# A change to a kernel

A Trainium2 kernel in raw Bass. Each change is traced through the code before it is run; then its result is given, and at the end why.

## The reference

~~~python
import math
import jax, jax.numpy as jnp
from jax import lax
import numpy as np
D_MODEL = 1024
BATCH = 1
SEQ = 512
DEPTH = 2
CHUNK = 64
N_MIXERS = 2
N_A = (DEPTH + 1) // 2
N_B = DEPTH // 2
N_HEADS_A = 16
HEAD_DIM_A = D_MODEL // N_HEADS_A
Q_BLOCK = 128
D_RNN = D_MODEL
N_BLOCKS_B = 8
BLOCK_B = D_RNN // N_BLOCKS_B
CONV_B = 4
LRU_C = 8.0
D_FF = 2816
CONV_F = 3
D_PLE = 256
LN_EPS = 1e-5
ALPHA = (2.0 * DEPTH) ** 0.25
BETA = (8.0 * DEPTH) ** -0.25
kernel_name = "fox_rglru_deepnorm_convffn_hybrid"
def layer_norm(x, g, b):
    xf = x.astype(jnp.float32)
    mu = jnp.mean(xf, axis=-1, keepdims=True)
    xc = xf - mu
    var = jnp.mean(xc * xc, axis=-1, keepdims=True)
    y = xc * lax.rsqrt(var + LN_EPS) * g.astype(jnp.float32) + b.astype(jnp.float32)
    return y.astype(x.dtype)
def causal_dwconv(x, w, b):
    k, c = w.shape
    y = lax.conv_general_dilated(
        x, w[:, None, :].astype(x.dtype), window_strides=(1,), padding=[(k - 1, 0)],
        dimension_numbers=("NWC", "WIO", "NWC"), feature_group_count=c)
    return y + b.astype(x.dtype)
def forgetting_attention(x, w_in, b_f, w_out):
    bsz, s, _ = x.shape
    h, dh = N_HEADS_A, HEAD_DIM_A
    proj = x @ w_in
    q, k, v, fg = jnp.split(proj, [D_MODEL, 2 * D_MODEL, 3 * D_MODEL], axis=-1)
    q = q.reshape(bsz, s, h, dh).transpose(0, 2, 1, 3)
    k = k.reshape(bsz, s, h, dh).transpose(0, 2, 1, 3)
    v = v.reshape(bsz, s, h, dh).transpose(0, 2, 1, 3)
    log_f = jax.nn.log_sigmoid((fg + b_f).astype(jnp.float32))
    c = jnp.cumsum(log_f, axis=1).transpose(0, 2, 1)
    n_blk = s // Q_BLOCK
    qb = q.reshape(bsz, h, n_blk, Q_BLOCK, dh).transpose(2, 0, 1, 3, 4)
    cb = c.reshape(bsz, h, n_blk, Q_BLOCK).transpose(2, 0, 1, 3)
    pos_k = jnp.arange(s)
    scale = 1.0 / math.sqrt(dh)
    def one_block(args):
        q_i, c_i, i = args
        logits = jnp.einsum("bhqd,bhkd->bhqk", q_i, k).astype(jnp.float32) * scale
        logits = logits + c_i[..., None] - c[:, :, None, :]
        pos_q = i * Q_BLOCK + jnp.arange(Q_BLOCK)
        mask = pos_k[None, :] <= pos_q[:, None]
        logits = jnp.where(mask, logits, -jnp.inf)
        probs = jax.nn.softmax(logits, axis=-1)
        return jnp.einsum("bhqk,bhkd->bhqd", probs.astype(v.dtype), v)
    o = lax.map(one_block, (qb, cb, jnp.arange(n_blk)))
    o = o.transpose(1, 0, 3, 2, 4).reshape(bsz, s, D_MODEL)
    return o @ w_out
def rglru_block(x, w_in, conv_w, conv_b, w_a, b_a, w_i, b_i, lam, w_out):
    bsz, s, _ = x.shape
    proj = x @ w_in
    xb, gb = jnp.split(proj, [D_RNN], axis=-1)
    xb = causal_dwconv(xb, conv_w, conv_b)
    xh = xb.reshape(bsz, s, N_BLOCKS_B, BLOCK_B)
    r = jax.nn.sigmoid(jnp.einsum("bsnc,ncd->bsnd", xh, w_a) + b_a).reshape(bsz, s, D_RNN)
    ig = jax.nn.sigmoid(jnp.einsum("bsnc,ncd->bsnd", xh, w_i) + b_i).reshape(bsz, s, D_RNN)
    log_a = -LRU_C * r.astype(jnp.float32) * jax.nn.softplus(-lam.astype(jnp.float32))
    a = jnp.exp(log_a)
    mult = jnp.sqrt(-jnp.expm1(2.0 * log_a))
    u = mult * (ig * xb).astype(jnp.float32)
    def combine(left, right):
        a1, b1 = left
        a2, b2 = right
        return a1 * a2, a2 * b1 + b2
    _, hseq = lax.associative_scan(combine, (a, u), axis=1)
    y = hseq.astype(x.dtype) * jax.nn.gelu(gb)
    return y @ w_out
def conv_ffn(x, w_up, conv_w, conv_b, w_down):
    hdn = x @ w_up
    hdn = causal_dwconv(hdn, conv_w, conv_b)
    val, gate = jnp.split(hdn, [D_FF], axis=-1)
    return (jax.nn.gelu(gate) * val) @ w_down
def setup_inputs(seed: int = 0) -> dict:
    key = jax.random.key(seed)
    ks = jax.random.split(key, 32)
    f32 = jnp.float32
    nrm = lambda k, shape, sc: jax.random.normal(k, shape, f32) * sc
    x = nrm(ks[0], (BATCH, SEQ, D_MODEL), 1.0)
    p = nrm(ks[1], (DEPTH, BATCH, SEQ, D_PLE), 1.0)
    col_scale = jnp.concatenate([
        jnp.ones((2 * D_MODEL,), f32),
        jnp.full((D_MODEL,), BETA, f32),
        jnp.full((N_HEADS_A,), 0.1, f32)])
    a_w_in = nrm(ks[2], (N_A, D_MODEL, 3 * D_MODEL + N_HEADS_A), D_MODEL ** -0.5) * col_scale
    a_b_f = jnp.linspace(1.0, 6.0, N_HEADS_A, dtype=f32)[None, :] + nrm(ks[3], (N_A, N_HEADS_A), 0.1)
    a_w_out = nrm(ks[4], (N_A, D_MODEL, D_MODEL), D_MODEL ** -0.5 * BETA)
    b_w_in = nrm(ks[5], (N_B, D_MODEL, 2 * D_RNN), D_MODEL ** -0.5)
    b_conv_w = nrm(ks[6], (N_B, CONV_B, D_RNN), CONV_B ** -0.5)
    b_conv_b = nrm(ks[7], (N_B, D_RNN), 0.02)
    b_w_a = nrm(ks[8], (N_B, N_BLOCKS_B, BLOCK_B, BLOCK_B), BLOCK_B ** -0.5)
    b_b_a = nrm(ks[9], (N_B, N_BLOCKS_B, BLOCK_B), 0.02)
    b_w_i = nrm(ks[10], (N_B, N_BLOCKS_B, BLOCK_B, BLOCK_B), BLOCK_B ** -0.5)
    b_b_i = nrm(ks[11], (N_B, N_BLOCKS_B, BLOCK_B), 0.02)
    a_pow_c = jax.random.uniform(ks[12], (N_B, D_RNN), f32, 0.9, 0.999)
    a_base = a_pow_c ** (1.0 / LRU_C)
    b_lam = jnp.log(a_base) - jnp.log1p(-a_base)
    b_w_out = nrm(ks[13], (N_B, D_RNN, D_MODEL), D_RNN ** -0.5 * BETA)
    f_w_up = nrm(ks[14], (DEPTH, D_MODEL, 2 * D_FF), D_MODEL ** -0.5)
    f_conv_w = nrm(ks[15], (DEPTH, CONV_F, 2 * D_FF), CONV_F ** -0.5)
    f_conv_b = nrm(ks[16], (DEPTH, 2 * D_FF), 0.02)
    f_w_down = nrm(ks[17], (DEPTH, D_FF, D_MODEL), D_FF ** -0.5 * BETA)
    ln1_g = 1.0 + nrm(ks[18], (DEPTH, D_MODEL), 0.02)
    ln1_b = nrm(ks[19], (DEPTH, D_MODEL), 0.02)
    ln2_g = 1.0 + nrm(ks[20], (DEPTH, D_MODEL), 0.02)
    ln2_b = nrm(ks[21], (DEPTH, D_MODEL), 0.02)
    ple_w = nrm(ks[22], (DEPTH, D_PLE, D_MODEL), D_PLE ** -0.5 * BETA)
    ple_gate_w = nrm(ks[23], (DEPTH, D_MODEL, D_MODEL), D_MODEL ** -0.5)
    ple_gate_b = nrm(ks[24], (DEPTH, D_MODEL), 0.02)
    return {"x": x, "p": p,
            "a_w_in": a_w_in, "a_b_f": a_b_f, "a_w_out": a_w_out,
            "b_w_in": b_w_in, "b_conv_w": b_conv_w, "b_conv_b": b_conv_b,
            "b_w_a": b_w_a, "b_b_a": b_b_a, "b_w_i": b_w_i, "b_b_i": b_b_i,
            "b_lam": b_lam, "b_w_out": b_w_out,
            "f_w_up": f_w_up, "f_conv_w": f_conv_w, "f_conv_b": f_conv_b, "f_w_down": f_w_down,
            "ln1_g": ln1_g, "ln1_b": ln1_b, "ln2_g": ln2_g, "ln2_b": ln2_b,
            "ple_w": ple_w, "ple_gate_w": ple_gate_w, "ple_gate_b": ple_gate_b}
def reference(x, p, a_w_in, a_b_f, a_w_out,
              b_w_in, b_conv_w, b_conv_b, b_w_a, b_b_a, b_w_i, b_b_i, b_lam, b_w_out,
              f_w_up, f_conv_w, f_conv_b, f_w_down,
              ln1_g, ln1_b, ln2_g, ln2_b,
              ple_w, ple_gate_w, ple_gate_b):
    for i in range(DEPTH):
        j = i // N_MIXERS
        if i % N_MIXERS == 0:
            m = forgetting_attention(x, a_w_in[j], a_b_f[j], a_w_out[j])
        else:
            m = rglru_block(x, b_w_in[j], b_conv_w[j], b_conv_b[j], b_w_a[j], b_b_a[j],
                            b_w_i[j], b_b_i[j], b_lam[j], b_w_out[j])
        x = layer_norm(ALPHA * x + m, ln1_g[i], ln1_b[i])
        ff = conv_ffn(x, f_w_up[i], f_conv_w[i], f_conv_b[i], f_w_down[i])
        x = layer_norm(ALPHA * x + ff, ln2_g[i], ln2_b[i])
        gate = jax.nn.sigmoid(x @ ple_gate_w[i] + ple_gate_b[i])
        x = x + gate * (p[i] @ ple_w[i])
    return x
_drawn_inputs = setup_inputs
def setup_inputs(seed=0):
    import zlib
    import numpy as np
    out = dict(_drawn_inputs(seed))
    spreads = {}
    factors = {'b_conv_b': 2.724, 'b_b_a': 64.0, 'b_b_i': 52.981, 'f_conv_b': 6.27, 'ple_gate_b': 8.0}
    for name, (base, spread) in spreads.items():
        noise = np.random.default_rng([zlib.crc32(name.encode()), seed]).standard_normal(out[name].shape)
        drawn = base * np.exp(spread * noise) if base else spread * noise
        out[name] = __import__('jax').numpy.asarray(drawn.astype(out[name].dtype))
    for name, factor in factors.items():
        out[name] = (out[name] * factor).astype(out[name].dtype)
    return out
~~~

## The kernel

This version passes the check below. Parts that the changes do not touch are left out, as marked.

~~~python
from contextlib import ExitStack
import concourse.bass as bass
from concourse import mybir
F32 = mybir.dt.float32
F32R = mybir.dt.float32r
BF16 = mybir.dt.bfloat16
ALU = mybir.AluOpType
ACT = mybir.ActivationFunctionType
AX_X = mybir.AxisListType.X
P = 128
SEQ = 512
D_MODEL = 1024
DEPTH = 2
HEADS = 16
HEAD_DIM = D_MODEL // HEADS
# ... lines 16 to 19 left out
LN_EPS = 1e-5
ALPHA = (2.0 * DEPTH) ** 0.25
KT = D_MODEL // P
FT = D_FF // P
PAIRS = HEADS // 2
QT = SEQ // P
UNIT = KT * P
TOGETHER = 5
OUT_TOGETHER = (5, 7)
SHIFT_TILES = 3
SLOTS = 4
# ... lines 31 to 36 stand in the diff
def _columns():
    at = 0
    for layer in range(DEPTH):
        for name, n in (("ln1_g", KT), ("ln1_b", KT), ("ln2_g", KT), ("ln2_b", KT), ("gate_b", KT),
                        ("conv", 2 * FT * (CONV_F + 1))):
            COLS[name, layer] = at
# ... lines 43 to 47 left out
N_COLS = _columns()
# ... lines 49 to 61 left out
def plan():
    whole = [UNIT]
    down = [8 * P, 7 * P, 7 * P]
# ... lines 65 to 73 left out
        before, at = list(filled), first
# ... lines 75 to 83 left out
def hybrid_trunk_kernel(nc, xT, pT, w_square, w_down, w_forget, b_forget, w_lru, columns, outT):
    phases = plan()
    with ExitStack() as ctx:
        def sem(name):
            return ctx.enter_context(nc.semaphore(name))
# ... lines 89 to 91 left out
        at = [start]
        def place(name, shape, dt, where=None):
            n = 4 if dt != BF16 else 2
            for k in shape[1:]:
                n *= k
            n = (n + 63) // 64 * 64
            where = at if where is None else where
            t = nc.alloc_sbuf_tensor_at(name, shape, dt, offset=where[0])
            where[0] += n
            assert where[0] <= start + size, name
            return t
        x = place("x", [P, KT, SEQ], F32)
        x_hi_at = at[0]
        x_hi = place("x_hi", [P, KT, SEQ], F32R)
# ... lines 106 to 108 left out
        w_lo = place("w_lo", [P, SLOTS, UNIT], F32R)
        cols = place("cols", [P, N_COLS], F32)
        mean_of = place("mean_of", [P, P], F32)
        ident = place("ident", [P, P], F32)
        ident_bf = place("ident_bf", [P, P], BF16)
# ... lines 114 to 126 stand in the diff
        a = [tmp_at]
        p_hi = place("p_hi", [P, 2, SEQ], F32R, a)
        p_lo = place("p_lo", [P, 2, SEQ], F32R, a)
        shared = at[0]
        a = [shared]
# ... lines 132 to 140 left out
        v_tok = place("v_tok", [P, QT, P], F32, a)
        tri = QT * (QT + 1) // 2 * P
# ... lines 143 to 167 left out
        banks = [ctx.enter_context(nc.psum_tensor(f"bank{n}", [P, SEQ], F32)) for n in range(8)]
        c_dram = nc.dram_tensor("forget_rows", (HEADS, SEQ), F32, kind="Internal").ap()
        unit_loaded = [sem(f"unit_loaded{s}") for s in range(SLOTS)]
        unit_split = sem("unit_split")
        unit_used = sem("unit_used")
        inputs_loaded = sem("inputs_loaded")
        consts_set = sem("consts_set")
        x_hi_ready, x_lo_ready = sem("x_hi_ready"), sem("x_lo_ready")
        mix_hi_ready, mix_lo_ready = sem("mix_hi_ready"), sem("mix_lo_ready")
        fg_done, fg_abs, fg_exp, fg_rows = sem("fg_done"), sem("fg_abs"), sem("fg_exp"), sem("fg_rows")
        fg_stored, row_loaded = sem("fg_stored"), sem("row_loaded")
        q_read, kv_read = sem("q_read"), sem("kv_read")
        vt_done, vt_read = sem("vt_done"), sem("vt_read")
        s_done, max_ready, exp_ready, probs_ready = (sem("s_done"), sem("max_ready"), sem("exp_ready"),
                                                     sem("probs_ready"))
# ... lines 183 to 193 stand in the diff
        p_loaded, p_hi_ready, p_lo_ready, gated, emb_added = (
            sem(n) for n in ("p_loaded", "p_hi_ready", "p_lo_ready", "gated", "emb_added"))
        lru_w_loaded = [sem(f"lru_w_loaded{n}") for n in range(2)]
        lam_exp, lam_abs = sem("lam_exp"), sem("lam_abs")
        rg_first, rg_conv, rg_gates, rg_sig, rg_sqrt, rg_gelu, rg_y = (
            sem(n) for n in ("rg_first", "rg_conv", "rg_gates", "rg_sig", "rg_sqrt", "rg_gelu", "rg_y"))
        rg_x_read, rg_g_read, emb_done = sem("rg_x_read"), sem("rg_g_read"), sem("emb_done")
        stored = sem("stored")
# ... lines 202 to 209 left out
        def _(sp):
            sp.dma_start(x[:], xT).then_inc(inputs_loaded, 16)
            sp.dma_start(cols[:], columns).then_inc(inputs_loaded, 16)
# ... lines 213 to 215 left out
            for name, ph in phases.items():
                base = square_first[0]
                n = len(ph.slots)
                with sp.Fori(0, ph.iters) as i:
                    for r, s in enumerate(ph.slots):
                        sp.wait_ge(unit_split, ph.slot_free(i, r))
                        w = ph.widths[r]
                        if name.startswith("down"):
                            c = tail(ph.widths, r)
                            src = w_down[bass.ds(i * (n // 3) + (int(name[-1]) * KT + r // 3), 1), :, c:c + w]
                        else:
                            src = w_square[bass.ds(i * n + (base + r), 1), :, :]
                        sp.dma_start(stage[:, s, 0:w],
                                     src.rearrange("a p n -> (a p) n")).then_inc(unit_loaded[s], 16)
# ... lines 230 to 234 left out
                if not name.startswith("down"):
                    square_first[0] += ph.iters * n
            for m in range(KT):
                sp.wait_ge(emb_added, 4 + KT + m + 1)
                sp.dma_start(outT[m], x[:, m, :]).then_inc(stored, 16)
            sp.wait_ge(stored, 16 * KT)
        @block.gpsimd
        def _(pool):
            pool.sem_inc(unit_split, SLOTS)
# ... lines 244 to 249 stand in the diff
            pool.drain()
            pool.memset(q_ext[HEAD_DIM:HEAD_DIM + 1, :, :], 1.0)
            pool.drain()
            for m in (ident, ident_bf):
                pool.affine_select(out=m[:], in_=m[:], compare_op=ALU.is_equal, fill=0.0, base=0,
# ... lines 255 to 258 left out
            pool.sem_inc(consts_set, 1)
            for ph in phases.values():
                with pool.Fori(0, ph.iters) as i:
                    for r, s in enumerate(ph.slots):
                        w = ph.widths[r]
                        pool.wait_ge(unit_loaded[s], ph.fills(i, r) * 16)
                        pool.wait_ge(unit_used, ph.slot_free(i, r))
                        pool.tensor_tensor(waiter[:], waiter[:], waiter[:], ALU.mult)
# ... lines 267 to 269 left out
                        pool.tensor_tensor(w_lo[:, s, 0:w], stage[:, s, 0:w], w_hi[:, s, 0:w].bitcast(F32),
                                           ALU.subtract).then_inc(unit_split, 1)
        @block.tensor
        def _(pe):
            pe.sem_inc(unit_used, SLOTS)
            def unit_ready(ph, i, r):
                pe.wait_ge(unit_split, ph.done(i, r))
# ... lines 277 to 280 left out
            def whole_tile(ph, i, r, bank, hi, lo, beside={}):
                unit_ready(ph, i, r)
                for k in range(KT):
                    if k - 1 in beside:
                        beside[k - 1]()
                    mm = three(banks[bank][:], ph.slots[r], k * P, hi[:, k, :], lo[:, k, :], k == 0, k == KT - 1)
                mm.then_inc(unit_used, 1)
# ... lines 288 to 299 stand in the diff
                mm = pe.matmul(banks[0][0:HEADS, :], wf[:, k, :], x[:, k, :], start=(k == 0), stop=(k == KT - 1))
            mm.then_inc(fg_done, 1)
            qkv = phases["qkv"]
            S_AT = [(3, 384), (4, 0), (3, 0), (2, 0)]
            def project(j, r, bank, beside={}):
                whole_tile(qkv, j, r, bank, x_hi, x_lo, beside)
            def scores(j, h):
# ... lines 307 to 311 left out
                for t in (3, 2, 0, 1):
                    bank, c = S_AT[t]
                    w = (t + 1) * P
                    pe.matmul(banks[bank][:, c:c + w], q_ext[0:HEAD_DIM + 1, h, t * P:(t + 1) * P],
                              k_ext[0:HEAD_DIM + 1, h, 0:w], start=True, stop=False, skip_group_check=True)
                    mm = pe.matmul(banks[bank][:, c + w - P:c + w], ident_bf[:], mask_bf[:], start=False,
                                   stop=True, skip_group_check=True)
                mm.then_inc(s_done, 1)
            PT_AT = [(5, 0), (6, 0), (5, 0), (5, 256)]
            def turn_probs(j, h, step):
# ... lines 322 to 324 left out
                for kt in ((0,), (1,), (2, 3))[step]:
                    bank, c = PT_AT[kt]
                    for t in range(kt, QT):
                        a0 = (t * (t + 1) // 2 + kt) * P
                        mm = pe.transpose(banks[bank][:, c + (t - kt) * P:c + (t - kt + 1) * P],
                                          probs[:, h, a0:a0 + P], ident[:])
                mm.then_inc(pt_done, 1)
            def sum_values(j, h, tiles):
                if h == 0 and tiles[0] == 0:
                    pe.wait_ge(vt_read, j + 1)
                for kt in tiles:
                    w, c0 = (QT - kt) * P, sum(QT - t for t in range(kt)) * P
                    pe.wait_ge(pt_read, j * 6 + (h * 3 + min(kt, 2) + 2))
                    mm = pe.matmul(banks[7][h * HEAD_DIM:(h + 1) * HEAD_DIM, kt * P:SEQ],
                                   v_tok[:, kt, h * HEAD_DIM:(h + 1) * HEAD_DIM], probs_t[:, c0:c0 + w],
                                   start=(kt == 0), stop=(kt == QT - 1), skip_group_check=True)
                if tiles[-1] == QT - 1:
                    mm.then_inc(pv_done, 1)
            def turn_values(j):
                pe.wait_ge(kv_read, j * 2 + 2)
                pe.wait_ge(o_read, j + 1)
                for t in range(QT):
                    mm = pe.transpose(banks[7][:, t * P:(t + 1) * P], v_chan[:, t * P:(t + 1) * P], ident[:])
                mm.then_inc(vt_done, 1)
            def head(j, h, at):
# ... lines 350 to 352 left out
                beside = {}
# ... lines 354 to 370 left out
            EARLY_OUT = [(k, r) for r in range(3) for k in range(KT - 1)]
            def early_out(r, beside):
                unit_ready(phases["out0"], 0, r)
                for k, _ in EARLY_OUT[:KT - 1]:
# ... lines 375 to 378 left out
                    if k in beside:
                        beside[k]()
            scores(PAIRS - 1, 0)
            pe.wait_ge(kv_read, PAIRS * 2)
            early_out(0, {TURN_AT: lambda: turn_values(PAIRS - 1)})
            scores(PAIRS - 1, 1)
# ... lines 385 to 391 stand in the diff
                    pe.wait_ge(tile_read[name], r + 1)
                steps = [(k, r) for k in range(together) for r in range(4)]
                steps += [(k, r) for r in range(4) for k in range(together, KT)]
                steps = [step for step in steps if step not in started]
                waited = set()
                for k, r in steps:
                    if k == 0 and bank_free is not None:
                        bank_free(r)
                    if k not in waited:
                        waited.add(k)
                        pe.wait_ge(ready, count + k + 1)
                    mm = three(banks[r][:], ph.slots[r], k * P, hi[:, k, :], lo[:, k, :], k == 0, k == KT - 1)
                    if k == KT - 1:
                        mm.then_inc(unit_used, 1)
                if between is not None:
                    between()
# ... lines 408 to 415 stand in the diff
                for part in range(3):
                    r = half * 3 + part
                    unit_ready(ph, i, r)
                    for c in range(ph.widths[r] // P):
                        if k >= FT - 4:
                            pe.wait_ge(h_lo_ready, layer * FT + 2 + k + 1)
                        mm = three(banks[half][:], ph.slots[r], c * P, h_hi[:, k, :], h_lo[:, k, :],
# ... lines 423 to 428 stand in the diff
                        down_tile(name, layer, i, half)
            def ple_tiles(name, layer, a, b):
                ph = phases[name]
                for m in range(a, b):
                    r, c = m // 4, m % 4
                    if c == 0:
                        unit_ready(ph, 0, r)
                    pe.wait_ge(p_lo_ready, (layer + 1) * 2)
                    if m >= 4:
                        pe.wait_ge(tile_read[name], m - 3)
                    for k in range(2):
                        mm = three(banks[2 + m % 4][:], ph.slots[r], (c * 2 + k) * P, p_hi[:, k, :], p_lo[:, k, :],
                                   k == 0, k == 1)
                    mm.then_inc(emb_done, 1)
                    if c == 3:
                        pe.wait_ge(emb_done, layer * KT + m + 1)
                        pe.sem_inc(unit_used, 1)
                if b == KT:
# ... lines 447 to 465 stand in the diff
            rest_of_layer(0)
            rg = phases["rg"]
            pe.sem_inc(rg_gates, 2)
            def rg_gate_products(i, half):
                pe.wait_ge(rg_conv, i * 2 + (half + 1))
# ... lines 471 to 475 left out
            def rg_round(i, first):
                for r in range(4):
# ... lines 478 to 482 left out
                    whole_tile(rg, i, r, r, next_hi, next_lo,
# ... lines 484 to 493 left out
        def _(dve):
            def log1p_twice(q, e, den, q2, acc):
                dve.tensor_scalar(den, e, 2.0, None, ALU.add)
                dve.drain()
                dve.reciprocal(q2, den)
                dve.drain()
                dve.tensor_tensor(q, e, q2, ALU.mult)
                dve.drain()
                dve.tensor_tensor(q2, q, q, ALU.mult)
                dve.drain()
                dve.tensor_scalar(acc, q2, LOG1P_TERMS[-1], None, ALU.mult)
                dve.drain()
                for c in LOG1P_TERMS[-2:0:-1]:
                    dve.scalar_tensor_tensor(acc, acc, c, q2, ALU.add, ALU.mult)
                    dve.drain()
                dve.scalar_tensor_tensor(acc, acc, LOG1P_TERMS[0], q, ALU.add, ALU.mult)
                dve.drain()
            def norm_tile(n, m):
                xm = x[:, m, :]
# ... lines 513 to 533 stand in the diff
                        dve.wait_ge(x_hi_ready, (x_round[0] * KT) + m)
                        dve.tensor_tensor(x_lo[:, m - 1, :], x[:, m - 1, :], x_hi[:, m - 1, :].bitcast(F32),
                                          ALU.subtract).then_inc(x_lo_ready, 1)
                    dve.drain()
                x_round[0] += 1
            x_round = [0]
            def residual_phase(name, n, per_round, units):
                ph = phases[name]
                def residual(i, r, add_from, add_to):
                    dve.wait_ge(unit_used, ph.done(i, (r + 1) * units - 1))
                    xm = x[:, bass.ds(i * per_round + r, 1), :].rearrange("p a n -> p (a n)") \
                        if not isinstance(i, int) else x[:, i * per_round + r, :]
                    dve.scalar_tensor_tensor(xm, xm, ALPHA, banks[r][:], ALU.mult,
                                             ALU.add).then_inc(tile_read[name], 1)
                    dve.drain()
                    if add_from is not None:
                        dve.tensor_tensor(add_to, add_from, xm, ALU.add)
                def add_square(m, first):
                    dve.wait_ge(square_done, n * KT + m + 1)
                    if first:
                        dve.tensor_copy(squares[:], dist[:, 0, :])
                    else:
                        dve.tensor_tensor(squares[:], squares[:], dist[:, m % 2, :], ALU.add)
                    dve.drain()
                tiles = [(m // per_round, m % per_round) for m in range(KT)]
                residual(*tiles[0], None, None)
                residual(*tiles[1], x[:, 0, :], part_total[:])
                residual(*tiles[2], part_total[:], part_total[:])
                dve.drain()
                dve.sem_inc(part_sum, 1)
# ... lines 564 to 579 stand in the diff
                dve.tensor_tensor(x_lo[:, m, :], x[:, m, :], x_hi[:, m, :].bitcast(F32),
                                  ALU.subtract).then_inc(x_lo_ready, 1)
            x_round[0] = 1
            dve.wait_ge(fg_done, 1)
            z, e, r0, r1 = (fg[:, n, :] for n in range(4))
            dve.tensor_scalar(z, banks[0][0:HEADS, :], bf[:, 0:1], None, ALU.add)
            dve.drain()
            dve.scalar_tensor_tensor(e, z, -1.0, z, ALU.mult, ALU.max).then_inc(fg_abs, 1)
            dve.wait_ge(fg_exp, 1)
            log1p_twice(r0, e, r1, r1, total[0:HEADS, :])
            dve.tensor_scalar(z, z, -1.0, 0.0, ALU.mult, ALU.max)
            dve.memset(r0, 1.0)
            dve.drain()
            dve.scalar_tensor_tensor(e, total[0:HEADS, :], 2.0, z, ALU.mult, ALU.add)
            dve.drain()
            dve.tensor_tensor_scan(r1, r0, e, 0.0, ALU.mult, ALU.add).then_inc(fg_rows, 1)
            def queries(j):
# ... lines 597 to 602 left out
                dve.sem_inc(q_read, 1)
# ... lines 604 to 609 left out
            def normalise(j, h):
# ... lines 611 to 618 left out
                dve.sem_inc(probs_ready, 1)
            def mixed(j):
                dve.wait_ge(mix_hi_ready, j + 1)
                lo = mix_lo[:, bass.ds(j, 1), :].rearrange("p a n -> p (a n)")
                hi = mix_hi[:, bass.ds(j, 1), :].rearrange("p a n -> p (a n)")
                dve.tensor_tensor(lo, banks[7][:], hi.bitcast(F32), ALU.subtract)
                dve.drain()
                dve.sem_inc(mix_lo_ready, 1)
                dve.sem_inc(o_read, 1)
            dve.sem_inc(o_read, 1)
# ... lines 629 to 633 left out
            dve.sem_inc(q_read, 1)
# ... lines 635 to 647 left out
            def conv_ffn(layer):
                name = f"up{layer}"
                base = COLS["conv", layer]
                with dve.Fori(0, FT // 2) as i:
                    for half in range(2):
                        for part in (1, 0):
# ... lines 654 to 656 left out
                            dve.wait_ge(conv_first, layer * 2 * FT + i * 4 + (half * 2 + (2 - part)))
# ... lines 658 to 660 left out
                            dve.scalar_tensor_tensor(t[:, 2:SEQ], banks[r][:, 0:SEQ - 2], cols[:, bass.ds(c, 1)],
                                                     t[:, 2:SEQ], ALU.mult, ALU.add).then_inc(conv_done, 1)
# ... lines 663 to 669 left out
                        lo = h_lo[:, bass.ds(i * 2 + half, 1), :].rearrange("p a n -> p (a n)")
                        hi = h_hi[:, bass.ds(i * 2 + half, 1), :].rearrange("p a n -> p (a n)")
# ... lines 672 to 678 left out
            def gate(layer):
                last = layer == DEPTH - 1
                with dve.Fori(0, 2) as i:
                    for r in range(4):
# ... lines 683 to 690 left out
                        if not last:
                            for m in next_tiles(r):
                                dve.wait_ge(x_hi_ready, i * 4 + (x_round[0] * KT + m + 1))
                                dve.tensor_tensor(one(next_lo, i * 4 + m), one(x, i * 4 + m),
                                                  one(next_hi, i * 4 + m).bitcast(F32),
                                                  ALU.subtract).then_inc(x_lo_ready, 1)
                x_round[0] += not last
            def rest_of_layer(layer):
                residual_phase(f"out{layer}", 2 * layer, 4, 1)
                dve.sem_inc(tile_read[f"up{layer}"], 4)
                layer_norm(2 * layer, layer, "ln1_g")
                dve.sem_inc(tile_read[f"down{layer}"], 2)
# ... lines 703 to 712 left out
            dve.tensor_tensor(le, lz, cols[:, c:c + KT], ALU.max).then_inc(lam_abs, 1)
# ... lines 714 to 719 left out
            dve.tensor_scalar(lz, lam4[:, 5, :], -2.0, None, ALU.mult).then_inc(lam_abs, 1)
            dve.sem_inc(h_lo_ready, 2)
            dve.sem_inc(emb_added, 4)
            for layer in range(DEPTH):
                dve.sem_inc(tile_read[f"out{layer}"], 4)
            rest_of_layer(0)
            dve.sem_inc(rg_x_read, 2)
            def rg_convolve(i, half):
# ... lines 728 to 734 left out
                dve.sem_inc(rg_x_read, 1)
                dve.sem_inc(rg_conv, 1)
# ... lines 737 to 747 left out
            def rg_output(i, half):
                dve.wait_ge(rg_gelu, i * 2 + (half + 1))
                dve.tensor_tensor(state[:, half, :], state[:, half, :], gelu_g[:, half, :],
                                  ALU.mult).then_inc(rg_y, 1)
            def rg_low(i, half):
                dve.wait_ge(mix_hi_ready, i * 2 + (half + 1 + KT))
                m = i * 2 + half
                dve.tensor_tensor(one(mix_lo, m), state[:, half, :], one(mix_hi, m).bitcast(F32),
                                  ALU.subtract).then_inc(mix_lo_ready, 1)
# ... lines 757 to 762 left out
        def _(act):
            x_round = [0]
            def norm_squares(n):
                act.wait_ge(shift_done, n + 1)
                act.copy(shift[:], banks[6][:]).then_inc(shift_ready, 1)
                for m in range(KT):
                    act.wait_ge(dist_ready, n * KT + m + 1)
# ... lines 770 to 782 stand in the diff
            for m in range(KT):
                act.copy(x_hi[:, m, :], x[:, m, :]).then_inc(x_hi_ready, 1)
            act.wait_ge(fg_abs, 1)
            act.activation(fg[:, 1, :], fg[:, 1, :], ACT.Exp, scale=-1.0).then_inc(fg_exp, 1)
            act.wait_ge(fg_rows, 1)
            act.dma_start(c_dram, fg[:, 3, :]).then_inc(fg_stored, 16)
            act.wait_ge(fg_stored, 16)
            def keys(j, scored):
# ... lines 791 to 795 left out
                for h in range(2):
                    act.copy(k_ext[0:HEAD_DIM, h, :], banks[1][h * HEAD_DIM:(h + 1) * HEAD_DIM, :])
                act.drain()
                act.sem_inc(kv_read, 1)
            def values(j, turned):
# ... lines 801 to 803 left out
                act.copy(v_chan[:], banks[0][:]).then_inc(kv_read, 1)
            def token_values(j):
                act.wait_ge(vt_done, j + 1)
                act.copy(v_tok[:].rearrange("p t c -> p (t c)"), banks[7][:]).then_inc(vt_read, 1)
            def exponentials(j, h, weighed):
                if weighed:
                    act.wait_ge(pt_done, j * 6 - (3 - h * 3))
                for n, (t, (bank, c)) in enumerate(((3, (2, 0)), (2, (3, 0)), (0, (3, 384)), (1, (4, 0)))):
                    act.wait_ge(max_ready, j * 8 + (h * 4 + max(n + 1, 3 if n in (1, 2) else 0)))
                    a0, w = t * (t + 1) // 2 * P, (t + 1) * P
                    act.activation(probs[:, h, a0:a0 + w], banks[bank][:, c:c + w], ACT.Exp,
                                   bias=stat[:, h, t:t + 1], accum_out=stat[:, h, 4 + t:5 + t])
                    act.drain()
                    act.sem_inc(exp_ready, 1)
            def turned_probs(j, h, weighed):
                for step, (bank, a0, w) in enumerate(((5, 0, 512), (6, 512, 384), (5, 896, 384))):
# ... lines 820 to 822 left out
                    act.copy(probs_t[:, a0:a0 + w], banks[bank][:, 0:w]).then_inc(pt_read, 1)
# ... lines 824 to 838 left out
            act.sem_inc(pt_read, 1)
# ... lines 840 to 845 left out
            def conv_ffn(layer):
                name = f"up{layer}"
                base = COLS["conv", layer]
                with act.Fori(0, FT // 2) as i:
                    for half in range(2):
                        act.wait_ge(unit_used, phases[name].done(i, half * 2 + 1))
                        act.wait_ge(h_lo_ready, i * 2 + (layer * FT + half + 1))
                        for part in (1, 0):
                            r = half * 2 + part
                            c = (i * 4 + r) * (CONV_F + 1) + base
                            act.activation(tmp[:, r, :], banks[r][:], ACT.Identity, bias=cols[:, bass.ds(c + 3, 1)],
                                           scale=cols[:, bass.ds(c + 2, 1)]).then_inc(conv_first, 1)
# ... lines 858 to 863 left out
            def embedding_input(layer):
# ... lines 865 to 868 left out
                for k in range(2):
                    act.copy(p_hi[:, k, :], p_in[:, k, :]).then_inc(p_hi_ready, 1)
            def embedding(layer, a, b):
                for m in range(a, b):
                    act.wait_ge(emb_done, layer * KT + m + 1)
                    act.copy(emb[:, m, :], banks[2 + m % 4][:]).then_inc(tile_read[f"ple{layer}"], 1)
            def gate(layer):
                name = f"gate{layer}"
                with act.Fori(0, 2) as i:
                    for r in range(4):
                        act.wait_ge(unit_used, phases[name].done(i, r))
                        act.wait_ge(emb_added, i * 4 + (layer * KT + r + 1))
                        act.activation(tmp[:, r, :], banks[r][:], ACT.Sigmoid,
                                       bias=cols[:, bass.ds(i * 4 + (COLS["gate_b", layer] + r), 1)])\
                            .then_inc(gated, 1)
                        act.drain()
                        act.sem_inc(tile_read[name], 1)
                        if layer < DEPTH - 1:
                            for m in next_tiles(r):
                                act.wait_ge(emb_added, i * 4 + (4 + layer * KT + m + 1))
                                act.copy(one(next_hi, i * 4 + m), one(x, i * 4 + m)).then_inc(x_hi_ready, 1)
            def rest_of_layer(layer):
                norm_squares(2 * layer)
                layer_norm(2 * layer, layer, "ln1_b")
# ... lines 893 to 901 stand in the diff
            rest_of_layer(0)
            act.wait_ge(lam_abs, 2)
            act.sem_inc(rg_sig, 2)
            act.sem_inc(rg_g_read, 2)
            rg = phases["rg"]
            def col(c):
                return cols[:, c:c + 1] if isinstance(c, int) else cols[:, bass.ds(c, 1)]
            def rg_blocks(i, reused):
                if reused:
                    act.wait_ge(rg_y, i * 2)
                for half in range(2):
                    c = (i * 2 + half) * (CONV_B + 1) + COLS["rg_conv"]
                    act.wait_ge(unit_used, rg.done(i, half))
                    act.activation(conv_x[:, half, :], banks[half][:], ACT.Identity, bias=col(c + CONV_B),
                                   scale=col(c + (CONV_B - 1))).then_inc(rg_first, 1)
                for half in range(2):
                    m = i * 2 + half
                    act.wait_ge(rg_gates, m + 3)
                    act.activation(gate_r[:, half, :], banks[4 + half * 2][:], ACT.Sigmoid,
                                   bias=col(m + COLS["rg_ba"]))
                    act.activation(gate_i[:, half, :], banks[5 + half * 2][:], ACT.Sigmoid,
                                   bias=col(m + COLS["rg_bi"]))
                    act.drain()
                    act.sem_inc(rg_sig, 1)
# ... lines 926 to 930 left out
                for half in range(2):
                    act.activation(half_t[:, half, :], half_t[:, half, :], ACT.Sqrt).then_inc(rg_sqrt, 1)
                for half in range(2):
# ... lines 934 to 936 left out
                    act.sem_inc(rg_g_read, 1)
                for half in range(2):
                    act.wait_ge(rg_y, i * 2 + (half + 1))
                    act.copy(one(mix_hi, i * 2 + half), state[:, half, :]).then_inc(mix_hi_ready, 1)
# ... lines 941 to 949 left out
def kernel(**inputs):
# ... lines 951 to 957 left out
    def rest(layer):
        up = _tiles(g["f_w_up"][layer])
        out = [up[half * FT + j] for j in range(FT) for half in range(2)]
        ple = _tiles(g["ple_w"][layer])
# ... lines 962 to 968 left out
    for layer in range(DEPTH):
# ... lines 970 to 995 left out
~~~

## The check

Each version is built for the chip and then run in the instruction-level simulator with its race detector on. The run must end, and the outputs must be finite and agree with the reference within bounds. A version can fail by a data race, a semaphore race, a deadlock, NaN or inf, wrong values, a read of memory that it has not written, or a refusal by the build. The simulator fills memory that was never written with NaN and refuses most reads of bytes that still belong to an earlier tile. The race detector takes semaphore waits and drains, with what follows from them, as order. Queue order serves between TensorE's matmuls and transposes, except in the row-tile case below; on another engine it does not order a compute instruction's write after an earlier compute instruction's read, whatever the distance. It also counts as data races, when nothing orders them, two engines on one PSUM bank and 32-partition quadrant, reads included; two matmuls from different row tiles of one tiling mode into one bank and quadrant; and two Pool instructions in which different Q7 cores both read or both write the same 16 partitions, the cores being counted from each operand's start partition. A wait on an engine's compute instruction covers its earlier compute instructions. Most reads of SBUF or PSUM bytes last written under another tensor's name are refused, padding included.

## Change 1, to the kernel above

~~~diff
--- before.py
+++ after.py
@@ -31,6 +31,8 @@
 TURN_AT = 2
 FIRST_AT = (1, 1, 4, 5, 6)
 SECOND_AT = (0, 0, 2, 3, 4)
+PARTS_AT = 5
+PLE_AT = (0, 1, 3)
 MASKED = -3.0e38
 LOG1P_TERMS = [1.0 / (2 * n + 1) for n in range(9)]
 COLS = {}
@@ -114,13 +116,14 @@
         mask_bf = place("mask_bf", [P, P], BF16)
         waiter = place("waiter", [P, 1], F32)
         lam4 = place("lam4", [P, 6, KT], F32)
+        less_shift = place("less_shift", [P, 1], F32)
+        norm_stat = place("norm_stat", [P, 2 * QT], F32)
         shift_of = place("shift_of", [P, P], F32)
         part_total = place("part_total", [P, SEQ], F32)
         squares = part_total
         shift = place("shift", [P, SEQ], F32)
         dist = place("dist", [P, 2, SEQ], F32)
         total = place("total", [P, SEQ], F32)
-        spread = total
         tmp_at = at[0]
         tmp = place("tmp", [P, 4, SEQ], F32)
         p_in = place("p_in", [P, 2, SEQ], F32, [x_hi_at])
@@ -183,11 +186,12 @@
         pt_done, pt_read, pv_done = sem("pt_done"), sem("pt_read"), sem("pv_done")
         o_read = sem("o_read")
         tile_read = {n: sem(f"{n}_read") for n in phases if n not in ("qkv", "rg")}
-        sum_ready, mean_done, var_done, var_ready, dev_ready, scaled, part_sum, shift_done = (
-            sem(n) for n in ("sum_ready", "mean_done", "var_done", "var_ready", "dev_ready", "scaled",
-                             "part_sum", "shift_done"))
-        shift_ready = sem("shift_ready")
-        dist_ready, square_done, square_ready = sem("dist_ready"), sem("square_done"), sem("square_ready")
+        part_sum, shift_done, shift_ready, parts_ready, sum_ready, mean_done, var_done, var_ready = (
+            sem(n) for n in ("part_sum", "shift_done", "shift_ready", "parts_ready", "sum_ready", "mean_done",
+                             "var_done", "var_ready"))
+        dev_ready, diag_ready, spread_done, scaled = (
+            sem(n) for n in ("dev_ready", "diag_ready", "spread_done", "scaled"))
+        dist_ready, square_done = sem("dist_ready"), sem("square_done")
         x_ready, conv_first, conv_done, gelu_done, h_ready, h_hi_ready, h_lo_ready = (
             sem(n) for n in ("x_ready", "conv_first", "conv_done", "gelu_done", "h_ready", "h_hi_ready",
                              "h_lo_ready"))
@@ -244,6 +248,7 @@
             pool.memset(waiter[:], 0.0)
             pool.memset(shift_of[:], 1.0 / (SHIFT_TILES * P))
             pool.memset(mean_of[:], 1.0 / D_MODEL)
+            pool.memset(less_shift[:], -1.0 / P)
             pool.memset(ident[:], 1.0)
             pool.memset(ident_bf[:], 1.0)
             pool.memset(mask_bf[:], 0.0)
@@ -288,12 +293,30 @@
             def norm_shift(n):
                 pe.wait_ge(part_sum, n + 1)
                 pe.matmul(banks[6][:], shift_of[:], part_total[:], start=True, stop=True).then_inc(shift_done, 1)
+            def token_sums(c, src, weights, start, stop):
+                for t in range(QT):
+                    mm = pe.matmul(banks[6][:, c + t:c + t + 1], src[:, t * P:(t + 1) * P], weights,
+                                   start=start and t == 0, stop=stop, skip_group_check=True)
+                return mm
+            def norm_parts(n):
+                pe.wait_ge(parts_ready, n + 1)
+                pe.matmul(banks[7][:], mean_of[:], total[:], start=True, stop=False)
+                token_sums(0, shift, less_shift[:], True, False)
+                token_sums(0, total, mean_of[:, 0:1], False, False)
+                token_sums(QT, squares, mean_of[:, 0:1], False, False)
             def norm_mean(n):
                 pe.wait_ge(sum_ready, n + 1)
-                pe.matmul(banks[7][:], mean_of[:], total[:], start=True, stop=True).then_inc(mean_done, 1)
+                pe.matmul(banks[7][:], mean_of[:], x[:, KT - 1, :], start=False, stop=True).then_inc(mean_done, 1)
+                token_sums(0, x[:, KT - 1, :], mean_of[:, 0:1], False, True)
             def norm_square(n):
-                pe.wait_ge(square_ready, n + 1)
-                pe.matmul(banks[6][:], mean_of[:], squares[:], start=True, stop=True).then_inc(var_done, 1)
+                pe.wait_ge(square_done, (n + 1) * KT)
+                token_sums(QT, dist[:, (KT - 1) % 2, :], mean_of[:, 0:1], False, True).then_inc(var_done, 1)
+            def norm_spread(n):
+                for t in range(QT):
+                    pe.wait_ge(diag_ready, n * QT + t + 1)
+                    mm = pe.matmul(banks[6][:, t * P:(t + 1) * P], mean_of[:], dist[:, 0, t * P:(t + 1) * P],
+                                   start=True, stop=True, skip_group_check=True)
+                mm.then_inc(spread_done, 1)
             pe.wait_ge(inputs_loaded, 64)
             pe.wait_ge(consts_set, 1)
             for k in range(KT):
@@ -385,7 +408,8 @@
             early_out(1, head(PAIRS - 1, 0, FIRST_AT))
             pe.wait_ge(exp_ready, PAIRS * 8)
             early_out(2, head(PAIRS - 1, 1, SECOND_AT))
-            def square_phase(name, hi, lo, ready, count, together, between=None, bank_free=None, started=()):
+            def square_phase(name, hi, lo, ready, count, together, between=None, bank_free=None, started=(),
+                             beside_last={}):
                 ph = phases[name]
                 for r in range(4):
                     unit_ready(ph, 0, r)
@@ -408,8 +432,8 @@
                 with pe.Fori(1, ph.iters) as i:
                     for r in range(4):
                         pe.wait_ge(tile_read[name], i * 4 + (r + 1))
-                        whole_tile(ph, i, r, r, hi, lo)
-            def down_tile(name, layer, i, half):
+                        whole_tile(ph, i, r, r, hi, lo, beside_last if r == 3 else {})
+            def down_tile(name, layer, i, half, beside=None):
                 ph = phases[name]
                 pe.wait_ge(tile_read[name], i * 2 + (half + 1))
                 k = 0
@@ -423,6 +447,8 @@
                                    k == 0, k == FT - 1)
                         k += 1
                     mm.then_inc(unit_used, 1)
+                    if part == 1 and beside is not None:
+                        beside()
             def down_rounds(name, layer, a, b):
                 with pe.Fori(a, b) as i:
                     for half in range(2):
@@ -447,19 +473,25 @@
                     pe.wait_ge(tile_read[name], KT - 2)
             def rest_of_layer(layer):
                 square_phase(f"out{layer}", mix_hi, mix_lo, mix_lo_ready, layer * KT,
-                             OUT_TOGETHER[layer], lambda: norm_shift(2 * layer), rg_bank_free if layer else None, () if layer else EARLY_OUT)
+                             OUT_TOGETHER[layer], lambda: norm_shift(2 * layer), rg_bank_free if layer else None, () if layer else EARLY_OUT,
+                             {PARTS_AT: lambda: norm_parts(2 * layer)})
                 norm_mean(2 * layer)
                 norm_square(2 * layer)
+                norm_spread(2 * layer)
                 square_phase(f"up{layer}", x_hi, x_lo, x_lo_ready, (layer * 3 + 1) * KT, TOGETHER)
                 pe.wait_ge(tile_read[f"up{layer}"], 4 + 2 * FT - 2)
                 down_rounds(f"down{layer}", layer, 0, KT // 4)
                 norm_shift(2 * layer + 1)
-                down_rounds(f"down{layer}", layer, KT // 4, KT // 2)
-                ple_tiles(f"ple{layer}", layer, 0, 1)
+                down_rounds(f"down{layer}", layer, KT // 4, KT // 2 - 1)
+                down_tile(f"down{layer}", layer, KT // 2 - 1, 0)
+                down_tile(f"down{layer}", layer, KT // 2 - 1, 1, lambda: norm_parts(2 * layer + 1))
+                ple_tiles(f"ple{layer}", layer, 0, PLE_AT[0])
                 norm_mean(2 * layer + 1)
-                ple_tiles(f"ple{layer}", layer, 1, 3)
+                ple_tiles(f"ple{layer}", layer, PLE_AT[0], PLE_AT[1])
                 norm_square(2 * layer + 1)
-                ple_tiles(f"ple{layer}", layer, 3, KT)
+                ple_tiles(f"ple{layer}", layer, PLE_AT[1], PLE_AT[2])
+                norm_spread(2 * layer + 1)
+                ple_tiles(f"ple{layer}", layer, PLE_AT[2], KT)
                 square_phase(f"gate{layer}", x_hi, x_lo, x_lo_ready, (layer * 3 + 2) * KT, TOGETHER)
             def rg_bank_free(r):
                 pe.wait_ge((rg_x_read, rg_g_read)[r // 2], KT + 1 + r % 2)
@@ -513,21 +545,26 @@
                 dve.tensor_tensor(dist[:, m % 2, :], xm, shift[:], ALU.subtract).then_inc(dist_ready, 1)
             def layer_norm(n, layer, g):
                 dve.wait_ge(mean_done, n + 1)
-                dve.tensor_tensor(dist[:, 0, :], banks[7][:], shift[:], ALU.subtract)
-                dve.drain()
-                dve.tensor_tensor(dist[:, 0, :], dist[:, 0, :], dist[:, 0, :], ALU.mult)
-                dve.drain()
+                dve.tensor_tensor(x[:, 0, :], x[:, 0, :], banks[7][:], ALU.subtract)
                 dve.wait_ge(var_done, n + 1)
-                dve.tensor_tensor(spread[:], banks[6][:], dist[:, 0, :], ALU.subtract).then_inc(var_ready, 1)
-                dve.tensor_tensor(x[:, 0, :], x[:, 0, :], banks[7][:], ALU.subtract)
+                dve.tensor_copy(norm_stat[:, 0:QT], banks[6][:, 0:QT])
+                dve.drain()
+                dve.tensor_tensor(norm_stat[:, 0:QT], banks[6][:, 0:QT], norm_stat[:, 0:QT], ALU.mult)
+                dve.drain()
+                dve.tensor_tensor(norm_stat[:, QT:2 * QT], banks[6][:, QT:2 * QT], norm_stat[:, 0:QT],
+                                  ALU.subtract).then_inc(var_ready, 1)
                 dve.wait_ge(dev_ready, n + 1)
-                dve.reciprocal(spread[:], spread[:])
-                dve.drain()
+                dve.reciprocal(norm_stat[:, 0:QT], norm_stat[:, QT:2 * QT])
+                dve.drain()
+                for t in range(QT):
+                    dve.tensor_scalar(dist[:, 0, t * P:(t + 1) * P], ident[:], norm_stat[:, t:t + 1],
+                                      float(D_MODEL), ALU.mult, ALU.mult).then_inc(diag_ready, 1)
+                dve.wait_ge(spread_done, n + 1)
                 for m in range(KT + 1):
                     if m < KT:
                         c = COLS[g, layer] + m
-                        dve.scalar_tensor_tensor(x[:, m, :], x[:, m, :], cols[:, c:c + 1], spread[:], ALU.mult,
-                                                 ALU.mult).then_inc(scaled, 1)
+                        dve.scalar_tensor_tensor(x[:, m, :], x[:, m, :], cols[:, c:c + 1], banks[6][:],
+                                                 ALU.mult, ALU.mult).then_inc(scaled, 1)
                     if m < KT - 1:
                         dve.tensor_tensor(x[:, m + 1, :], x[:, m + 1, :], banks[7][:], ALU.subtract)
                     if m > 0:
@@ -564,16 +601,16 @@
                 residual(*tiles[3], part_total[:], total[:])
                 dve.wait_ge(shift_ready, n + 1)
                 for m in range(KT):
-                    if m >= 4:
+                    if m == KT - 1:
+                        add_square(m - 1, False)
+                        dve.sem_inc(parts_ready, 1)
+                        residual(*tiles[m], None, None)
+                        dve.sem_inc(sum_ready, 1)
+                    elif m >= 4:
                         residual(*tiles[m], total[:], total[:])
-                    if m == KT - 1:
-                        dve.drain()
-                        dve.sem_inc(sum_ready, 1)
                     norm_tile(n, m)
-                    if m > 0:
+                    if 0 < m < KT - 1:
                         add_square(m - 1, m == 1)
-                add_square(KT - 1, False)
-                dve.sem_inc(square_ready, 1)
             dve.wait_ge(inputs_loaded, 64)
             for m in range(KT):
                 dve.wait_ge(x_hi_ready, m + 1)
@@ -770,13 +807,14 @@
                     act.activation(dist[:, m % 2, :], dist[:, m % 2, :], ACT.Square).then_inc(square_done, 1)
             def layer_norm(n, layer, b, beside=None):
                 act.wait_ge(var_ready, n + 1)
-                act.activation(spread[:], spread[:], ACT.Sqrt, bias=LN_EPS).then_inc(dev_ready, 1)
+                act.activation(norm_stat[:, QT:2 * QT], norm_stat[:, QT:2 * QT], ACT.Sqrt,
+                               bias=LN_EPS).then_inc(dev_ready, 1)
                 for m in range(KT):
                     c = COLS[b, layer] + m
                     act.wait_ge(scaled, n * KT + m + 1)
-                    act.activation(x[:, m, :], x[:, m, :], ACT.Identity, bias=cols[:, c:c + 1])
-                    act.drain()
-                    act.copy(x_hi[:, m, :], x[:, m, :]).then_inc(x_hi_ready, 1)
+                    act.activation(x_hi[:, m, :], x[:, m, :], ACT.Identity, bias=cols[:, c:c + 1])
+                    act.activation(x[:, m, :], x[:, m, :], ACT.Identity,
+                                   bias=cols[:, c:c + 1]).then_inc(x_hi_ready, 1)
                     if beside is not None and m < KT // 2:
                         beside(m)
             act.wait_ge(inputs_loaded, 64)
@@ -893,9 +931,10 @@
                 conv_ffn(layer)
                 embedding_input(layer)
                 norm_squares(2 * layer + 1)
-                embedding(layer, 0, 4)
+                embedding(layer, 0, PLE_AT[2])
                 act.sem_inc(tile_read[f"gate{layer}"], 4)
-                layer_norm(2 * layer + 1, layer, "ln2_b", lambda m: embedding(layer, KT // 2 + m, KT // 2 + m + 1))
+                layer_norm(2 * layer + 1, layer, "ln2_b",
+                           lambda m: embedding(layer, KT // 2 + m if m else PLE_AT[2], KT // 2 + m + 1))
                 gate(layer)
             act.wait_ge(lam_abs, 1)
             act.activation(lam4[:, 1, :], lam4[:, 1, :], ACT.Exp, scale=-1.0).then_inc(lam_exp, 1)
~~~

### Trace

1. The hunks.
- Constants: `PARTS_AT = 5`, `PLE_AT = (0, 1, 3)`.
- SBUF: new `less_shift` [128,1] and `norm_stat` [128,8]; the alias `spread` goes.
- Semaphores: `parts_ready`, `diag_ready`, `spread_done` added, `square_ready` removed.
- Pool: memset of `less_shift`.
- TensorE: `token_sums` (one-column matmuls into bank 6), `norm_parts`, `norm_spread`; `norm_mean` and `norm_square` now finish open groups in banks 7 and 6.
- `square_phase` and `down_tile` gain hooks; the last down round is unrolled; ple tiles are re-cut.
- DVE `layer_norm`: per-token statistics, diagonal blocks in `dist[:,0]`, scale read from bank 6.
- DVE `residual_phase`: tile 7 is no longer added to `total` or `squares`.
- ACT `layer_norm`: Sqrt on `norm_stat`; two activations replace activation, drain, copy.
- ACT embedding ranges.

2. New buffers. Growth is about 128 bytes after rounding to 64; no sum can be formed. `less_shift` is set before the printed `pool.drain()` and `consts_set`, and TensorE waits `consts_set` ≥ 1. `norm_stat[:,0:4]` is written by `tensor_copy`, `[:,4:8]` by the subtract, each before its first read.

3. Bank 6 accumulation. The Trainium skill, "PSUM — Partial Sum Buffer", states that a start matmul clears the written-bits of the whole bank on its quadrants, and that later groups on disjoint columns then overwrite first. `token_sums(0, shift, ..., True, False)` sets start only at t = 0: column 0 is written, columns 1..3 overwrite, `total` adds on 0..3, `squares` overwrites 4..7, then `x[:,7]` adds on 0..3 and `dist[:,1]` adds on 4..7. Do the ple tiles between disturb this? With PLE_AT they are m = 0 and m = 1, 2, banks 2, 3, 4, so the bits of 6 and 7 survive. In `norm_spread` each t starts and stops on its own 128 columns; nothing accumulates.

4. Arithmetic. Columns 0..3: −sum(shift)/128 + sum(total)/1024 + sum(x7)/1024 = mean − shift, as `shift` is equal on all partitions. `total` holds tiles 0..3 plus m = 4, 5, 6. `squares` holds tiles 0..5 from the loop and tile 6 from the m = 7 branch; tile 7 is `dist[:,1]`. Variance = columns 4..7 − (mean − shift)². Spread: sum over p of (1/1024)·ident·rstd·1024 = rstd of the column's token. Each DVE `tensor_tensor` has one PSUM input only. This agrees with the reference.

5. `parts_ready`. Can it wait in a cycle? In the out phase the hook fires at k = 6 of tile 7; DVE needs residuals up to tile 6 (`unit_used` of tile 6, already issued) and `square_done` ≥ 8n+7, which follows `dist_ready` from `norm_tile(n,6)`. Nothing needs tile 7. In the down phase the hook follows part 1 of tile 7, same needs. `add_square` ends in `dve.drain()`, so `total`, `squares` are complete at the increment. ACT's read of bank 6 (`shift` copy) is covered: DVE waited `shift_ready` ≥ n+1 before it. The hook sits in `Fori(1, ph.iters)` of an 8-tile phase with 4 per round, one trip.

6. `sum_ready` and `x[:,7]`. `residual(*tiles[7], None, None)` drains, then increments. `norm_mean` writes bank 7 and increments `mean_done`, then its token sums still read `x[:,7]`. DVE rewrites `x[:,7]` at m = 6 of the scale loop, after `var_done`, which rides on a later matmul and covers them.

7. Bank 6 between DVE and TensorE. DVE reads it after `var_done`. `norm_spread` writes after `diag_ready` ≥ 4n+1, a later DVE instruction, covering those reads. DVE reads again after `spread_done`. The next `norm_shift` and `norm_parts` follow `part_sum` and `parts_ready`, both after drains. `dist[:,0]` is rewritten after `add_square(6)` and its drain, and after `var_done` ← `square_done` ≥ 8(n+1). The next `norm_tile` write follows `spread_done`. Closed.

8. `norm_stat` on DVE. `reciprocal` writes 0:4, which the subtract read. The subtract increments `var_ready`, ACT waits on it and increments `dev_ready`, DVE waits on that: ordered. The subtract on `x[:,0]` is followed by drains before the scale.

9. Embedding counts. ACT copies 0..2, then beside m = 0 gives 3..4, then 5, 6, 7: eight copies. TensorE tile 3 comes after `norm_spread`; tile 4 waits `tile_read` ≥ 1, tile 7 ≥ 4. ACT's copies 0..2 need `emb_done` up to 3, issued before `norm_spread` without waiting on ACT's `layer_norm`. `norm_square` needs only `norm_squares`, earlier in ACT's stream. No cycle appears.

10. ACT `layer_norm`, n = 0, m = 0. After `wait_ge(scaled, 1)`:
`act.activation(x_hi[:, m, :], x[:, m, :], ...)` reads `x[:,0,:]`;
`act.activation(x[:, m, :], x[:, m, :], ...)` writes `x[:,0,:]`.
Does anything order that write after the earlier read? The `act.drain()` of the old block is removed. The first activation increments no semaphore, and no wait stands between the two. The check states that off TensorE queue order does not order a write after an earlier read, whatever the distance. `then_inc(x_hi_ready)` on the second orders only later waiters. The pair is an unordered read and write of the same 2 KiB per partition, on every m and every norm.

11. Remaining places. Writing `x_hi` (float32r) by activation, plain fp32 one-column matmuls and a pointer-plus-immediate `tensor_scalar`: the operands sit in SBUF with PSUM fp32 output, K = 128, M = 128; on float32r output of an activation the Trainium skill does not say. DVE's `x_lo` waits `x_hi_ready`, which covers both activations.

12. Weighing. The PSUM flags, counts and arithmetic close, and no deadlock precedes the first norm. The one fault is step 10, independent of schedule and met in the first layer norm at m = 0. A build refusal of a new operand form is a smaller possibility. The forecast is a data race on `x[:,0,:]` on ScalarE.

Verdict before the run: it fails with a data race (chance of passing: 6 in 100).

### Result

The version passed the check.

## Why change 1 passed

A near version gave wrong values:

~~~text
output 0 (1, 512, 1024): relative error 1.826e+00 (under 2e-2 is asked for); farthest at (0, 292, 85): 12.77074909210205 for 1.8048697710037231
~~~

From that version to this one:

~~~diff
--- before.py
+++ after.py
@@ -297,5 +297,5 @@
                 for t in range(QT):
                     mm = pe.matmul(banks[6][:, c + t:c + t + 1], src[:, t * P:(t + 1) * P], weights,
-                                   start=start, stop=stop, skip_group_check=True)
+                                   start=start and t == 0, stop=stop, skip_group_check=True)
                 return mm
             def norm_parts(n):
@@ -304,5 +304,5 @@
                 token_sums(0, shift, less_shift[:], True, False)
                 token_sums(0, total, mean_of[:, 0:1], False, False)
-                token_sums(QT, squares, mean_of[:, 0:1], True, False)
+                token_sums(QT, squares, mean_of[:, 0:1], False, False)
             def norm_mean(n):
                 pe.wait_ge(sum_ready, n + 1)
~~~

The weakest place is bank 6, where eight one-column sums stay open together on all four quadrants. The Trainium skill, "PSUM — Partial Sum Buffer", states that a start matmul clears the written-bits of its whole bank, and that a matmul without start overwrites where the bit is clear. `start=start and t == 0`, with `True` passed only for `shift`, leaves one clearing matmul, the first. Columns 1..7 overwrite once and then add.

In the near version `start=start` cleared on every t, so `total` overwrote columns 0..2. The `squares` call with `True` left only column 7 set. By hand (not run): `x[:, KT - 1, :]` overwrites columns 0..3 and `dist` overwrites 4..6, so tokens 0..383 get roughly one tile's share of eight of the variance, and too large a scale. The message fits: token 292 lies in block 2, with 12.77 for 1.80.

The undrained ScalarE pair, reading then rewriting `x[:, m, :]`, was not reported, although the check's wording on a write after an earlier read counts against it. Likely reason (not run): the second activation is in place, reading exactly the slice that the first one read and that it overwrites. The pass settles nothing about the chip.

The trace in hindsight. Step 10 went wrong: "The pair is an unordered read and write of the same 2 KiB per partition". Its facts hold: no drain, wait or increment stands between the two activations. It assumed that the check's sentence on a write after an earlier read covers a writer that also reads those bytes, and step 12 called the fault "independent of schedule". The printed sign was `act.activation(x[:, m, :], x[:, m, :], ...)`, in place over the same pattern, with neither instruction reading the other's output. That case was never weighed. No printed line proves the exemption; only the result shows the pair accepted, so doubt was due, not a chance of 6. The passing version has the pair.

Step 3 closed the real risk, with one slip: only ple tile 0 (bank 2) runs while the bank 6 sums are open; tiles 1 and 2 follow `norm_square`. The other counts recount correctly.

To carry over. Where several one-column sums stay open in one PSUM bank and quadrant, check that only the first matmul issued carries start and follow the written-bits column by column. Where a removed drain leaves a ScalarE read followed by an in-place rewrite of the same slice, treat the race as doubtful: this check accepted such a pair.
